# A change to a kernel

A Trainium2 kernel in raw Bass. Each change is traced through the code before it is run; then its result is given, and at the end why.

## The inputs

From the reference program:

~~~python
D_MODEL = 1024
BATCH = 1
SEQ = 256
DEPTH = 2
HEAD_DIM_ATTN = 64
N_HEADS_SB = 8
N_HEADS_DIL = 8
WIDTH_SB = N_HEADS_SB * HEAD_DIM_ATTN
WIDTH_DIL = N_HEADS_DIL * HEAD_DIM_ATTN
ATTN_WIDTH = WIDTH_SB + WIDTH_DIL
DIL_CONFIGS = ((128, 1), (512, 4), (2048, 16))
Q_BLOCK = 128
NUM_BUCKETS = 32
MAX_DISTANCE = 2048
N_HEADS_MLSTM = 8
HEAD_DIM_MLSTM = D_MODEL // N_HEADS_MLSTM
MLSTM_WIDTH = N_HEADS_MLSTM * HEAD_DIM_MLSTM
MLSTM_CHUNK = 128
CONV_WIDTH = 4
FORGET_BIAS_LO = 3.0
FORGET_BIAS_HI = 6.0
D_FF = 2816
N_EVEN = (DEPTH + 1) // 2
N_ODD = DEPTH // 2
EPS = 1e-6
CONV_WIDTH_2 = 512
CONV_KSIZE = 3
ATTN_HEADS = 8
HEAD_DIM = 64
ATTN_WIDTH_2 = ATTN_HEADS * HEAD_DIM
IDX_HEADS = 8
IDX_DIM = 64
INDEX_TOPK = 256
ROPE_THETA = 10000.0
POOL_WINDOWS = (2, 4, 8, 16)
POOL_GROUPS = 4
POOL_WIDTH = 512
POOL_GROUP_DIM = POOL_WIDTH // POOL_GROUPS
N_BRANCHES = 3
RMS_EPS = 1e-6
_drawn_inputs = setup_inputs
def setup_inputs(seed=0):
    out = dict(first_inputs(seed))
    for name, value in second_inputs(seed + 1).items():
        if name != "x":
            out[name + "_2"] = value
    return out
def setup_inputs(seed=0):
    import zlib
    import numpy as np
    out = dict(_drawn_inputs(seed))
    spreads = {}
    factors = {'mlstm_head_g': 4.692, 'q_norm_g_2': 8.0, 'k_norm_g_2': 8.0, 'pool_scale_2': 3.069}
    for name, (base, spread) in spreads.items():
        noise = np.random.default_rng([zlib.crc32(name.encode()), seed]).standard_normal(out[name].shape)
        drawn = base * np.exp(spread * noise) if base else spread * noise
        out[name] = jnp.asarray(drawn.astype(out[name].dtype))
    for name, factor in factors.items():
        out[name] = (out[name] * factor).astype(out[name].dtype)
    return out
~~~

## The kernel

This version passes the check below. Parts that the changes do not touch are left out, as marked.

~~~python
from contextlib import ExitStack
import numpy as np
import concourse.bass as bass
from concourse import mybir
F32 = mybir.dt.float32
F32R = mybir.dt.float32r
U16 = mybir.dt.uint16
ALU = mybir.AluOpType
ACT = mybir.ActivationFunctionType
AX_X = mybir.AxisListType.X
P = 128
SEQ = 256
NTOK = SEQ // P
D = 1024
KD = D // P
# ... lines 16 to 19 left out
COLS = 512
SLOT = KD * COLS
GU = COLS // 2
NGU = DFF // GU
DOWN = (4, 4, 6, 8)
HEADS = 8
DH = 64
# ... lines 27 to 31 left out
assert sum(DOWN) == KF and NGU * GU == DFF
class At:
    def __init__(self):
        self.chunk = self.block = self.group = self.row = 0
# ... lines 36 to 42 stand in the diff
    log_b = exact + (np.log(d / np.float32(exact)) / np.float32(np.log(max_distance / exact))
                     * np.float32(num_buckets - exact)).astype(np.int32)
# ... lines 45 to 90 left out
def program(nc, x, norm_g, ffn_w_gate, ffn_w_up, ffn_w_down, attn_w_in, attn_w_out, rel_bias,
# ... lines 92 to 100 left out
    sbuf_at = {}
    def sb(name, shape, dt=F32, offset=None):
        size = int(np.prod(shape[1:])) * 4
        if offset is None and size >= 4 * ROW:
            top[0] = whole_rows(top[0])
        sbuf_at[name] = top[0] if offset is None else offset
        t = nc.alloc_sbuf_tensor_at(name, list(shape), dt, offset=top[0] if offset is None else offset)
        if offset is None:
            top[0] += (size + 31) // 32 * 32
        return t
    def sem(name):
        return ctx.enter_context(nc.semaphore(name))
    with ctx:
        CW = sb("CW", [P, 2 * HEADS, 4])
# ... lines 115 to 120 left out
        XH = sb("XH", [P, KD, SEQ], F32R)
        XL = sb("XL", [P, KD, SEQ], F32R)
        XN = sb("XN", [P, NTOK, D])
        G = sb("G", [P, 2, D])
        ST = sb("ST", [P, NTOK, COLS])
        SIDE = sb("SIDE", [P, NTOK, GU])
# ... lines 127 to 130 left out
        QZ = sb("QZ", [P, 2, HEADS, SEQ], offset=o)
        AH = sb("AH", [P, 4, SEQ], F32R, offset=o)
        AL = sb("AL", [P, 4, SEQ], F32R, offset=o + 4 * SEQ * 4)
        o += 2 * HEADS * SEQ * 4
        KT = sb("KT", [P, 2, HEADS // 2, SEQ], offset=o)
        o += HEADS * SEQ * 4
        VS = sb("VS", [P, 2, NTOK, HEADS, DH + 1], offset=o)
# ... lines 138 to 143 stand in the diff
        o += 2 * HEADS * SEQ * 4
        VA = sb("VA", [P, NTOK, HEADS, P + 1], offset=o)
        o += NTOK * HEADS * (P + 1) * 4
        SO = sb("SO", [P, NTOK, D], offset=o)
        o += NTOK * D * 4
        KN = sb("KN", [P, HEADS, P], offset=o)
        o += HEADS * P * 4
        CA = sb("CA", [P, HEADS, P + 1], offset=o)
# ... lines 152 to 193 left out
        RX = sb("RX", [P, 2])
# ... lines 195 to 213 left out
        PLANES = sb("PLANES", [P, NTOK, 2, GU], U16, offset=units_at + 6 * P * 4)
        TURNED = sb("TURNED", [P, NTOK, 2, 2, P], U16, offset=units_at + 7680)
        HID = sb("HID", [P, 2, SEQ], offset=units_at + 7680 + 2048)
# ... lines 217 to 222 stand in the diff
        GWH = sb("GWH", [P, KD, 2 * HEADS], F32R, offset=units_at + 6 * SEQ * 4 + KD * 2 * HEADS * 4)
        GWL = sb("GWL", [P, KD, 2 * HEADS], F32R, offset=units_at + 6 * SEQ * 4 + 2 * KD * 2 * HEADS * 4)
        MH = sb("MH", [P, 4, SEQ], F32R, offset=units_at)
        ML = sb("ML", [P, 4, SEQ], F32R, offset=units_at + 2 * 2 * SEQ * 4)
# ... lines 227 to 229 left out
        RELU = sb("RELU", [P, 2, 3 * P], offset=sbuf_at["BH"])
        IS = sb("IS", [P, 2, 3 * P], offset=sbuf_at["BL"])
# ... lines 232 to 259 left out
        ACC = ctx.enter_context(nc.psum_tensor("ACC", [P, 4, COLS], F32))
        ZB = ctx.enter_context(nc.psum_tensor("ZB", [P, COLS], F32))
        OB = ctx.enter_context(nc.psum_tensor("OB", [P, COLS], F32))
        TB = [ctx.enter_context(nc.psum_tensor(f"TB{i}", [P, COLS], F32)) for i in range(2)]
# ... lines 264 to 273 left out
        blocks_used = sem("blocks_used")
        groups_ready = sem("groups_ready")
        groups_hi = sem("groups_hi")
        groups_used = sem("groups_used")
# ... lines 278 to 312 left out
        mixed = sem("mixed")
# ... lines 314 to 322 left out
        planes_made = sem("planes_made")
        hidden_turned = sem("hidden_turned")
# ... lines 325 to 330 stand in the diff
        tables_loaded = sem("tables_loaded")
        pool_w_loaded = sem("pool_w_loaded")
# ... lines 333 to 346 left out
        after = CT[:, C_AFTER:C_AFTER + P]
        later = CT[:, C_LATER:C_LATER + P]
        one = CT[:, C_ONE:C_ONE + 1]
        rows = []
# ... lines 351 to 390 left out
        for s, slot in enumerate((21, 22, 23, 24, 25, 27, 28, 29, 30, 32)):
# ... lines 392 to 395 left out
        task(45, "merged")
        def attn_order():
            at_step, order = {}, []
            def place(q, *step):
                at_step.setdefault(q, []).append(step)
            for j in range(1, 6):
# ... lines 402 to 413 stand in the diff
                                    (12, "taken")):
                    place(q + delay + (2 if u == 0 and delay > 8 else 0), name, u)
            for u in (8, 9):
                q = 2 * KD * 5 + 6 + 5 * (u - 8)
                for delay, name in ((0, "scores"), (2, "logits"), (3, "weights")):
                    place(q + delay, name, u)
            q = 2 * KD * 5
            place(q + 9, "mixed", 0)
            place(q + 12, "turn", 8)
            place(q + 13, "masked", 8)
            place(q + 13, "mixed", 1)
            place(q + 15, "turn", 9)
            place(q + 15, "scores", 10)
            place(q + 15, "masked", 9)
            place(q + 15, "logits", 10)
# ... lines 429 to 437 left out
            for n in range(2 * KD):
                if n in weigh:
                    order += [("weigh", weigh[n]), ("taken", weigh[n])]
                if n in turn:
                    order += [("turn", turn[n]), ("masked", turn[n])]
                if n in scores:
                    order += [("scores", scores[n]), ("logits", scores[n]), ("weights", scores[n])]
                order += more.get(n, [])
# ... lines 446 to 451 left out
        for name, *of in ATTN:
            for g in range({"staged": 2, "turn": 1, "mixed": 1}.get(name, 0)):
                ATTN_GROUP[name, *of, g] = len(ATTN_GROUP)
# ... lines 455 to 460 stand in the diff
                at_step.setdefault(q, []).append(step)
            for j in range(1, 8):
# ... lines 463 to 466 left out
                if j < 7 and not scored:
                    place(q + 1, "hi", j + 1, 0)
# ... lines 469 to 480 stand in the diff
                    place(q + 4, "lo", j + 1, 0)
                    place(q + 8, "lo", j + 1, 1)
# ... lines 483 to 485 left out
            for delay, name in ((0, "gates"), (2, "turned"), (5, "forget"), (6, "sums"), (8, "by_head"), (12, "by_token"), (14, "exps")):
                place(q + delay, name)
            for half, q in ((0, 3 * 2 * KD), (1, 6 * 2 * KD)):
                for i in range(4):
# ... lines 490 to 494 left out
                    place(q + 11 + 2 * i, "taken", h)
# ... lines 496 to 536 left out
        MLSTM_GROUP = {}
# ... lines 538 to 558 left out
        block = ctx.enter_context(nc.Block())
        @block.sync
        def _(sp):
            at = At()
            def load(chunk, slot, wait, dst_src):
                if wait is not None:
                    sp.wait_ge(lo_ready, 2 * wait)
                for dst, src in dst_src:
                    sp.dma_start(dst, src).then_inc(raw_ready[slot], 16)
            def load_x(tok):
                sp.dma_start(X[:, tok, :], x[0].rearrange("(t p) d -> p t d", p=P)[:, tok, :]).then_inc(x_loaded[tok], 16)
            def tiles(slot, k, n):
                return RAW[:, slot, 0:k * n].rearrange("p (k n) -> p k n", k=k)
            def load_cols(w, k0, k, col, n):
                c = at.chunk
                dst = tiles(c % 2, k, n)
                src = w.rearrange("(k p) n -> p k n", p=P)[:, k0:k0 + k, col:col + n]
# ... lines 576 to 579 left out
            def ffn(layer, which):
# ... lines 581 to 588 left out
                def gate_up_parts():
                    dst = tiles(0, KD, COLS)
                    for q in range(FIRST_PARTS):
                        ks = slice(q * FIRST_K, (q + 1) * FIRST_K)
                        landed = first_loaded[q] if q < FIRST_PARTS - 1 else raw_ready[0]
                        sp.dma_start(dst[:, ks, 0:GU], wg[:, ks, 0:GU]).then_inc(landed, 16)
                        sp.dma_start(dst[:, ks, GU:COLS], wu[:, ks, 0:GU]).then_inc(landed, 16)
                        if q == 1:
                            load_x(1)
                def gate_up_halves():
                    dst = tiles(1, KD, COLS)
                    for half in range(2):
                        ks = slice(half * KD // 2, (half + 1) * KD // 2)
                        landed = raw_ready[1] if half else second_loaded
                        sp.dma_start(dst[:, ks, 0:GU], wg[:, ks, GU:2 * GU]).then_inc(landed, 16)
                        sp.dma_start(dst[:, ks, GU:COLS], wu[:, ks, GU:2 * GU]).then_inc(landed, 16)
                def turn():
                    sp.wait_ge(planes_made, at.hidden + 1)
                    if at.hidden:
                        sp.wait_ge(hidden_merged, at.hidden)
                    sp.dma_start_transpose(TURNED[:, :, :, :, :].rearrange("p t b k n -> p (t b k) n"),
                                           PLANES[:, :, :, :].rearrange("p t b f -> p (t b f)")).then_inc(hidden_turned, 16)
                    at.hidden += 1
                for j in range(NGU):
# ... lines 613 to 617 left out
                    elif c == 1:
# ... lines 619 to 622 left out
                for half in range(2):
                    k0 = 0
                    for q, k in enumerate(DOWN):
                        if half == 0 and q < LAG:
# ... lines 627 to 641 stand in the diff
            def mix2(layer):
                mgate = branch = out_half = 0
                for kind in ORDER:
                    if kind == "mgate":
                        gate = BRANCHES[mgate // 2][1]
                        load_cols(w_in_2[layer], 0, KD, W2["mgate"] + gate * D + (mgate % 2) * COLS, COLS)
                        mgate += 1
                    elif kind == "branch":
                        load_cols(BRANCHES[branch // 2][0][layer], 0, 4, (branch % 2) * COLS, COLS)
                        branch += 1
                    elif kind == "out":
                        load_cols(w_o_2[layer], 0, KD, out_half * COLS, COLS)
                        out_half += 1
                    elif kind == "ik_iw":
                        c, half = at.chunk, COLS // 2
                        dst = tiles(c % 2, KD, half + IKW)
                        src = w_in_2[layer].rearrange("(k p) n -> p k n", p=P)
# ... lines 659 to 663 left out
            sp.dma_start(CT[:, 0:P], c_tiles[:, 0:P]).then_inc(ident_loaded, 16)
# ... lines 665 to 667 left out
            for tok in range(NTOK):
                for half in range(2):
                    cols = slice(half * COLS, (half + 1) * COLS)
                    sp.wait_ge(x_ready, x_value(len(stages), tok, half))
                    sp.dma_start(out[0].rearrange("(t p) d -> p t d", p=P)[:, tok, cols], X[:, tok, cols]).then_inc(out_stored, 16)
            sp.wait_ge(out_stored, 16 * NTOK * 2)
        @block.tensor
        def _(pe):
            at = At()
            def by_kind(bank, xh, xl, wh, wl, chunk, k, tok, fresh):
                t = slice(tok * P, (tok + 1) * P)
                def of(x, w, part, start=False, stop=False):
# ... lines 680 to 838 left out
            def ffn(layer, which):
                c0, b0 = at.chunk, at.block
# ... lines 841 to 858 left out
            def staged(j_groups, used, b, of=ST):
# ... lines 860 to 862 left out
            def projections(n_staged, n_more, hooks=(), first=True, between0=None):
                c0, b0 = at.chunk, at.block
# ... lines 865 to 892 left out
            def attn(layer):
# ... lines 894 to 901 left out
                c0, b0, u0 = at.chunk, at.block, at.unit
# ... lines 903 to 1109 left out
            def mix2(layer):
# ... lines 1111 to 1131 left out
                def index(h):
                    if h == 0:
                        pe.wait_ge(index_key_ready, layer + 1)
                        pe.wait_ge(groups_used, at.group + 1)
                    if at.index >= 2:
                        pe.wait_ge(relu_ready, at.index - 1)
                    head_scores(KT2[halves(h), 1, h // 2, :], IKT[halves(h), :], (ZB, OB)[h % 2][:, 0:3 * P]).then_inc(index_z_ready, 1)
                    at.index += 1
# ... lines 1140 to 1190 left out
                def merged(half):
# ... lines 1192 to 1201 left out
                tasks = dict(ik=ik, q=lambda: roped(mid[0]), k=lambda: roped(mid[1]), iq=lambda: roped(ST),
# ... lines 1203 to 1205 left out
                             index=index, unit=unit, select=lambda tok, part: None, split=lambda branch: None,
# ... lines 1207 to 1231 left out
        def _(act):
# ... lines 1233 to 1312 left out
            def ffn(layer, which, next_size):
                prenorm(FULL)
                c0, b0, h0 = at.chunk, at.block, at.hidden
                def hidden_high(merged, at_k):
                    act.wait_ge(hidden_merged, merged)
                    nc.scalar.activation(HH[:, at_k, :], HID[:, :, :], ACT.Copy).then_inc(hidden_hi, 1)
# ... lines 1319 to 1346 left out
            def stage_block(j):
                if j > 0:
                    act.wait_ge(groups_ready, at.group)
                for tok in range(NTOK):
                    block_ready(tok, at.chunk, at.block)
                    ins = nc.scalar.activation(ST[:, tok, :], ACC[:, (at.block % 2) * 2 + tok, :], ACT.Copy,
                                               scale=RX[:, tok:tok + 1])
                ins.then_inc(blocks_used, 1)
            def out_product():
                c = at.chunk + 2
                at.front += 1
                def next_hi(part):
# ... lines 1359 to 1362 left out
                    nc.scalar.activation(WH[:, c % 2, cols], RAW[:, c % 2, cols], ACT.Copy).then_inc(hi_ready, 1)
# ... lines 1364 to 1381 left out
            def attn(layer, next_size):
# ... lines 1383 to 1385 left out
                c0, b0, u0, g0 = at.chunk, at.block, at.unit, at.group + 1
                staged_before = {1: 0, 3: 1, 4: 3}
                def evacuate(j, tok):
                    block_ready(tok, c0 + j, b0 + j)
                    src = ACC[:, pair(b0 + j) + tok, :]
                    if j in (2, 5):
# ... lines 1392 to 1398 stand in the diff
                        ins.then_inc(blocks_used, 1)
                def hi(j, half):
# ... lines 1401 to 1403 left out
                    cols = slice(half * SLOT // 2, (half + 1) * SLOT // 2)
                    nc.scalar.activation(WH[:, c % 2, cols], RAW[:, c % 2, cols], ACT.Copy).then_inc(hi_ready, 1)
                def broken(u):
# ... lines 1407 to 1412 left out
                    if u >= 2:
                        act.wait_ge(logits_ready, u0 + u - 1)
                        act.wait_ge(groups_ready, g0 + ATTN_GROUP["turn", u - 2, 0] + 1)
                    nc.scalar.activation(UA[:, u % 2, :], z, ACT.Sigmoid, scale=-1.0).then_inc(left_ready, 1)
                    nc.scalar.activation(UW[:, u % 2, :], z, ACT.Sigmoid).then_inc(taken_ready, 1)
                def weights(u):
# ... lines 1419 to 1421 left out
                    act.wait_ge(groups_ready, g0 + ATTN_GROUP["turn", u - 2, 0] + 1)
                    softmax_exp(u, UL[:, u % 2, :], scale=-1.0)
                def taken(u):
# ... lines 1425 to 1428 left out
                    nc.scalar.activation(XN[:, :, u * DH:(u + 1) * DH], o[:, :, 0:DH], ACT.Copy).then_inc(o_used, 1)
# ... lines 1430 to 1440 left out
                at.group = g0 + len(ATTN_GROUP)
# ... lines 1442 to 1444 left out
            def mlstm(layer, next_size):
                def gate_hi():
                    act.wait_ge(gate_weights, 16)
                    nc.scalar.activation(GWH[:, :, :], GWR[:, :, :], ACT.Copy).then_inc(gate_weights_hi, 1)
# ... lines 1449 to 1452 left out
                c0, b0, u0, g0 = at.chunk, at.block, at.unit, at.group
                staged_before = {1: 0, 3: 1, 4: 3}
                def evacuate(j, tok):
                    block_ready(tok, c0 + j, b0 + j)
# ... lines 1457 to 1463 stand in the diff
                        ins = nc.scalar.activation(VA[:, tok, 4 * (j // 5):4 * (j // 5) + 4, 0:P],
                                                   src.rearrange("p (h e) -> p h e", e=P), ACT.Copy, scale=scale)
                    else:
                        ins = nc.scalar.activation(SO[:, tok, (j - 6) * COLS:(j - 5) * COLS], src, ACT.Sigmoid, scale=scale)
                    if tok:
                        ins.then_inc(blocks_used, 1)
                def hi(j, half):
                    c = c0 + j
                    act.wait_ge(raw_ready[c % 2], raw_value(c))
                    act.wait_ge(weights_used, c)
# ... lines 1474 to 1491 stand in the diff
                    act.wait_ge(gates_pe, 1)
                    nc.scalar.activation(DT[0:2 * HEADS, 0, :], ZB[0:2 * HEADS, 0:SEQ], ACT.Copy).then_inc(gates_act, 1)
                def softplus():
# ... lines 1495 to 1497 left out
                    nc.scalar.activation(LS[:, :, :], LS[:, :, :], ACT.Exp, scale=-1.0).then_inc(exp_ready, 1)
                    act.wait_ge(exp_ready, at.ln)
                    nc.scalar.activation(LS[:, :, :], LS[:, :, :], ACT.Ln, bias=1.0).then_inc(gates_act, 1)
                def exps():
                    act.wait_ge(gates_dve, 4)
                    nc.scalar.activation(MUH[:, :], MU[:, :], ACT.Copy).then_inc(largest_hi, 1)
                    act.wait_ge(gates_dve, 5)
                    nc.scalar.activation(EX[:, :], EA[:, :], ACT.Exp).then_inc(gates_act, 1)
                def keys(half):
                    t = g0 + MLSTM_GROUP["keys", half, 0]
                    act.wait_ge(gates_act, 3)
                    act.wait_ge(groups_ready, t + 1)
# ... lines 1510 to 1513 left out
                def states(s):
                    t = g0 + MLSTM_GROUP["states", s, 0]
                    h, n = STATE_HEADS[s][0], len(STATE_HEADS[s])
                    act.wait_ge(groups_ready, t + 1)
                    nc.scalar.activation(CA[:, h:h + n, :].rearrange("p h e -> p (h e)"),
                                         TB[t % 2][:, 0:n * (P + 1)], ACT.Copy).then_inc(groups_used, 1)
# ... lines 1520 to 1530 left out
                def taken(h):
                    act.wait_ge(o_ready, u0 + h + 1)
                    o = (ZB, OB)[h % 2][:, 0:2 * (P + 1)].rearrange("p (i e) -> p i e", i=2)
                    nc.scalar.activation(XN[:, :, h * P:(h + 1) * P], o[:, :, 0:P], ACT.Copy).then_inc(ho_ready, 1)
# ... lines 1535 to 1545 left out
                steps = dict(evacuate=evacuate, hi=hi, tap=first_tap, silu=silu, gates=gates, turned=softplus, exps=exps, keys=keys, states=states, decay=decay,
                             taken=taken, squared=squared, mixed=mixed_hi)
# ... lines 1548 to 1555 left out
            def mix2(layer, next_size):
# ... lines 1557 to 1559 left out
                def index(h):
                    at.index += 1
                    act.wait_ge(index_z_ready, at.index)
                    if at.index > 2:
                        act.wait_ge(index_summed, at.index - 2)
                    nc.scalar.activation(RELU[:, h % 2, :], (ZB, OB)[h % 2][:, 0:3 * P], ACT.Relu, scale=(DH * HEADS) ** -0.5).then_inc(relu_ready, 1)
# ... lines 1566 to 1601 left out
                def queries():
                    for g in range(2):
                        act.wait_ge(groups_ready, at.group + 1)
                        src = TB[at.group % 2][:, :].rearrange("p (k n) -> p k n", k=2)
                        for odd in range(2):
                            rows = slice(DH * odd, DH * odd + DH)
                            ins = nc.scalar.activation(QZ2[rows, 4 * g + odd:4 * g + 4:2, :], src[rows, :, :], ACT.Copy, scale=DH ** -0.5)
                        ins.then_inc(groups_used, 1)
                        at.group += 1
# ... lines 1611 to 1632 left out
                for b, kind in enumerate(ORDER):
# ... lines 1634 to 1644 left out
                    if kind in ("q", "k", "iq"):
                        if kind != "iq":
                            act.wait_ge(rope_done, at.staged)
                            for tok in range(NTOK):
                                block_ready(tok, at.chunk, at.block)
                                nc.scalar.activation(SQ[:, tok, :], ACC[:, (at.block % 2) * 2 + tok, :], ACT.Square,
                                                     scale=RX[:, tok:tok + 1])
                        at.staged += 2 if kind == "iq" else 1
                        take_out(QS, ACT.Copy)
                    elif kind in ("ik_iw", "v"):
                        half = COLS // 2
                        heads = slice(HEADS // 2, HEADS) if kind == "ik_iw" else slice(0, HEADS // 2)
                        for tok in range(NTOK):
                            block_ready(tok, at.chunk, at.block)
                            src = ACC[:, (at.block % 2) * 2 + tok, :]
                            if kind == "ik_iw":
                                nc.scalar.activation(XN[:, tok, COLS:COLS + IKW], src[:, half:half + IKW], ACT.Copy,
                                                     scale=RX[:, tok:tok + 1])
# ... lines 1663 to 1673 left out
                    elif kind == "mgate":
                        act.wait_ge(blocks_used, at.block + 1)
                        act.wait_ge(groups_ready, at.group)
# ... lines 1677 to 1680 left out
            def softmax_exp(u, z=None, scale=1.0):
                z = ACC[:, u % 2, 0:3 * P] if z is None else z
                nc.scalar.activation(UW[:, u % 2, 0:P], z[:, 0:P], ACT.Exp, bias=NM[:, u % 2, 0:1], scale=scale)
                nc.scalar.activation(UW[:, u % 2, P:3 * P], z[:, P:3 * P], ACT.Exp,
                                     bias=NM[:, u % 2, 1:2], scale=scale).then_inc(w_ready, 1)
# ... lines 1686 to 1689 left out
        def _(pool):
# ... lines 1691 to 1696 left out
            def load_row(r):
                if r < len(rows):
                    pool.dma_start(G[:, r % 2, :], rows[r].partition_broadcast(P)).then_inc(row_loaded[r % 2], 16)
# ... lines 1700 to 1718 left out
            def constants():
# ... lines 1720 to 1729 left out
                pool.dma_start(CW[:, :, :], conv_taps).then_inc(small_loaded, 16)
                pool.dma_start(BG[:, :], mlstm_b_gates[0].partition_broadcast(P)).then_inc(small_loaded, 16)
            def ffn(layer, which):
# ... lines 1733 to 1736 left out
                for j in range(NGU):
                    pool.wait_ge(blocks_used, at.block + j + 2)
                    for b in range(2):
                        made = nc.gpsimd.tensor_copy(PLANES[:, :, b, :], halves_of_st[:, :, :, b])
                    made.then_inc(planes_made, 1)
                    at.hidden += 1
                    pool.wait_ge(hidden_turned, 16 * at.hidden)
                    if at.hidden > 1:
                        pool.wait_ge(hidden_lo, at.hidden - 1)
                    for b in range(2):
                        merged = nc.gpsimd.tensor_copy(halves_of_hid[:, :, :, :, b], TURNED[:, :, b, :, :].rearrange("p t k n -> p k t n"))
                    merged.then_inc(hidden_merged, 1)
# ... lines 1749 to 1754 stand in the diff
                at.rsqrt += 1
                pool.wait_ge(rsqrts, at.rsqrt)
                nc.gpsimd.memset(QZ[DH:P, :, 0::2, :], 0.0).then_inc(queries_zeroed, 1)
                pool.wait_ge(queries_zeroed, 1)
                nc.gpsimd.memset(QZ[0:DH, :, 1::2, :], 0.0).then_inc(queries_zeroed, 1)
                pool.wait_ge(queries_zeroed, 2)
                pool.wait_ge(bias_rows, 1)
# ... lines 1762 to 1774 stand in the diff
                    step(nc.gpsimd.tensor_scalar(HQ[:, :, hs], HQ[:, :, hs], 1.0 / P, EPS, ALU.mult, ALU.add))
                    nc.gpsimd.tensor_tensor(HF[:, :, hs], HQ[:, :, hs], HALF16[:, 0:NTOK * 4].rearrange("p (t h) -> p t h", t=NTOK),
# ... lines 1777 to 1809 left out
        def _(dve):
            at = At()
            def split_lo(c, slot, size):
                k, n = size
                for part, (lo, hi) in enumerate(((0, k // 2 * n), (k // 2 * n, k * n))):
                    dve.wait_ge(hi_ready, 2 * c + (part + 1))
                    nc.vector.tensor_tensor(WL[:, slot, lo:hi], RAW[:, slot, lo:hi],
                                            WH[:, slot, lo:hi].bitcast(F32), ALU.subtract).then_inc(lo_ready, 1)
# ... lines 1818 to 1918 left out
            def ffn(layer, which, next_size):
                prenorm()
                c0, b0, h0 = at.chunk, at.block, at.hidden
# ... lines 1922 to 1981 left out
            def attn(layer, next_size):
                nc.vector.memset(VS[:, :, :, :, DH:DH + 1], 1.0)
                prenorm()
                dve.wait_ge(groups_ready, at.group + 1)
                nc.vector.tensor_copy(BROW[:, :], TB[at.group % 2][0:HEADS, 0:3 * P]).then_inc(bias_rows, 1)
# ... lines 1987 to 1989 left out
                c0, u0, g0 = at.chunk, at.unit, at.group + 1
                def lo(j, half):
                    c = c0 + j
                    dve.wait_ge(hi_ready, 2 * c + half + 1)
                    cols = slice(half * SLOT // 2, (half + 1) * SLOT // 2)
                    nc.vector.tensor_tensor(WL[:, c % 2, cols], RAW[:, c % 2, cols], WH[:, c % 2, cols].bitcast(F32),
                                            ALU.subtract).then_inc(lo_ready, 1)
                def staged(j):
# ... lines 1998 to 2012 stand in the diff
                        dve.wait_ge(z_ready, u0 + u + 1)
                        dve.wait_ge(w_ready, u0 + u - 1)
                        if u == HEADS:
                            dve.wait_ge(bias_ready, 16)
                        for i, (lo, hi) in enumerate(((0, P), (P, 3 * P))):
                            ins = nc.vector.tensor_tensor_reduce(l[:, lo:hi], z[:, lo:hi], BT[:, u - HEADS, 0:hi - lo][:, ::-1], -1.0, -2 * NEG,
# ... lines 2019 to 2030 left out
                def masked(u):
                    t = g0 + ATTN_GROUP["turn", u, 0]
                    dve.wait_ge(groups_ready, t + 1)
                    if u >= 2:
                        dve.wait_ge(o_ready, u0 + u - 1)
                    nc.vector.tensor_tensor(UT[:, u % 2, :], TB[t % 2][:, 0:3 * P],
                                            past_t if u < HEADS else count_t, ALU.mult).then_inc(groups_used, 1)
                def taken(u):
# ... lines 2039 to 2042 left out
                    dst = XN[:, :, u * DH:(u + 1) * DH]
                    softmax_output(u, o, dst)
                def mixed_lo(g):
                    t = g0 + ATTN_GROUP["mixed", g, 0]
                    hi, lo = (AH, AL) if g < 2 else (XH, XL)
# ... lines 2048 to 2054 stand in the diff
                at.unit += 2 * HEADS
                at.group = g0 + len(ATTN_GROUP)
# ... lines 2057 to 2059 left out
            def mlstm(layer, next_size):
# ... lines 2061 to 2072 left out
                c0, b0, u0, g0 = at.chunk, at.block, at.unit, at.group
                H = HEADS
                def lo(j, half):
                    c = c0 + j
                    dve.wait_ge(hi_ready, 2 * c + half + 1)
                    cols = slice(half * SLOT // 2, (half + 1) * SLOT // 2)
# ... lines 2079 to 2096 stand in the diff
                        ins = nc.vector.scalar_tensor_tensor(GT[:, tok, :], OB[:, tok * 2 * H:(tok + 1) * 2 * H],
                                                             RX[:, tok:tok + 1], BG[:, :], ALU.mult, ALU.add)
# ... lines 2099 to 2103 left out
                def sums():
                    dve.wait_ge(gates_pe, 3)
                    src = OB[:, 4 * H:6 * H].rearrange("p (t h) -> p t h", t=2)
                    nc.vector.tensor_copy(BC[:, :, :], src)
                    nc.vector.tensor_tensor(VV[:, :, :], GT[:, :, 0:H], src, ALU.subtract).then_inc(gates_dve, 1)
# ... lines 2109 to 2141 left out
                def gated(half):
                    dve.wait_ge(gain_used, half + 1)
                    dve.wait_ge(blocks_used, b0 + 8 + half)
                    for pair_of in range(2):
                        cols = slice((2 * half + pair_of) * 2 * P, (2 * half + pair_of + 1) * 2 * P)
                        nc.vector.tensor_tensor(XN[:, :, cols], XN[:, :, cols], SO[:, :, cols], ALU.mult).then_inc(mixed, 1)
                def normed(half):
# ... lines 2149 to 2152 left out
                    for c in range(NTOK):
                        first = (2 + c) * H + 4 * half
# ... lines 2155 to 2173 left out
                def mixed_lo(g):
                    t = g0 + MLSTM_GROUP["mixed", g, 0]
                    hi, lo = (MH, ML) if g < 2 else (XH, XL)
# ... lines 2177 to 2179 left out
                parts = dict(lo=lo, conv=other_taps, turned=turned, forget=forget, sums=sums, by_head=by_head, by_token=by_token, exps=exps, weighted=weighted,
# ... lines 2181 to 2189 left out
            def mix2(layer, next_size):
# ... lines 2191 to 2225 left out
                def rotate(kind):
# ... lines 2227 to 2229 left out
                    elif kind == "ik_iw":
                        of = XN[:, :, COLS:]
# ... lines 2232 to 2236 left out
                b0 = at.block
# ... lines 2238 to 2242 left out
                def index(h):
                    at.index += 1
                    dve.wait_ge(relu_ready, at.index)
                    if h:
                        dve.wait_ge(index_summed, at.index - 1)
                    for tok, lo, hi in tiles:
                        r, s, w = RELU[:, h % 2, lo:hi], scores[:, lo:hi], IW[:, tok, h:h + 1]
                        if h == 0:
                            ins = nc.vector.tensor_scalar(s, r, w, None, ALU.mult)
                        else:
                            ins = nc.vector.scalar_tensor_tensor(s, r, w, s, ALU.mult, ALU.add)
                    ins.then_inc(index_summed, 1)
                def select(tok, part):
                    rounds = TOPK // 16
                    _, lo, hi = tiles[tok]
# ... lines 2258 to 2262 left out
                    for i in range(part * rounds, (part + 1) * rounds):
                        src = w if i else s
# ... lines 2265 to 2294 left out
                def conv_in():
                    for g in range(2):
                        dve.wait_ge(groups_ready, at.group + 1)
                        for tap in range(TAPS_2 - 1, -1, -1):
                            shift = TAPS_2 - 1 - tap
                            for kk in range(2):
                                tile = 2 * g + kk
                                src = TB[at.group % 2][:, kk * SEQ:(kk + 1) * SEQ - shift]
# ... lines 2303 to 2435 left out
~~~

## The check

Each version is built for the chip and then run in the instruction-level simulator with its race detector on. The run must end, and the outputs must be finite and agree with the reference within bounds. A version can fail by a data race, a semaphore race, a deadlock, NaN or inf, wrong values, a read of memory that it has not written, or a refusal by the build. The simulator fills memory that was never written with NaN and refuses most reads of bytes that still belong to an earlier tile. The race detector takes semaphore waits and drains, with what follows from them, as order. Queue order serves between TensorE's matmuls and transposes, except in the row-tile case below; on another engine it does not order a compute instruction's write after an earlier compute instruction's read, whatever the distance. It also counts as data races, when nothing orders them, two engines on one PSUM bank and 32-partition quadrant, reads included; two matmuls from different row tiles of one tiling mode into one bank and quadrant; and two Pool instructions in which different Q7 cores both read or both write the same 16 partitions, the cores being counted from each operand's start partition. A wait on an engine's compute instruction covers its earlier compute instructions. Most reads of SBUF or PSUM bytes last written under another tensor's name are refused, padding included.

## Change 1, to the kernel above

~~~diff
--- before.py
+++ after.py
@@ -36,7 +36,7 @@
         self.square = self.rsqrt = self.stage = self.gains_used = self.front = 0
         self.unit = self.ln = self.silu = self.rounded = 0
         self.staged = self.index = self.head_norm = self.side = self.branch = 0
-        self.hidden = 0
+        self.hidden = self.turned = 0
 def relative_bucket(dist, num_buckets=32, max_distance=2048):
     exact = num_buckets // 2
     d = np.maximum(dist, 1).astype(np.float32)
@@ -138,6 +138,8 @@
         o += 2 * NTOK * HEADS * (DH + 1) * 4
         BT = sb("BT", [P, HEADS, SEQ], offset=o)
         o += HEADS * SEQ * 4
+        attn_spare = (o + 31) // 32 * 32
+        o = attn_spare + 2 * SEQ * 4
         assert o <= top[0]
         o = arena
         QK = sb("QK", [P, 2 * HEADS, SEQ], offset=o)
@@ -217,6 +219,13 @@
         halves_of_st = ST[:, :, 0:GU].bitcast(U16).rearrange("p t (f b) -> p t f b", b=2)
         halves_of_hid = HID[:, :, :].bitcast(U16).rearrange("p k (t n b) -> p k t n b", t=NTOK, b=2)
         YC = sb("YC", [P, 2, 2 * SEQ], offset=units_at)
+        STAGED_SHAPE = [P, NTOK, 2, GU]
+        STAGED_PLANES = [sb(f"SP{g}", STAGED_SHAPE, U16, offset=sbuf_at["XN"] + g * D * 4 + COLS * 4) for g in range(2)]
+        last_of_ca = (sbuf_at["CA"] + HEADS // 2 * (P + 1) * 4 + 31) // 32 * 32
+        ATTN_TURNED = [sb(f"AT{g}", STAGED_SHAPE, U16, offset=at) for g, at in enumerate((attn_spare, sbuf_at["SIDE"]))]
+        MLSTM_TURNED = [sb(f"MT{g}", STAGED_SHAPE, U16, offset=at)
+                        for g, at in enumerate((sbuf_at["KN"] + HEADS // 2 * P * 4, last_of_ca))]
+        halves_of_all_st = ST[:, :, :].bitcast(U16).rearrange("p t (f b) -> p t f b", b=2)
         DT = sb("DT", [P, 2, SEQ], offset=units_at + 2 * 2 * SEQ * 4)
         small_at = [units_at + 4 * 2 * SEQ * 4]
         GWR = sb("GWR", [P, KD, 2 * HEADS], offset=units_at + 6 * SEQ * 4)
@@ -325,6 +334,11 @@
         hidden_merged = sem("hidden_merged")
         hidden_hi = sem("hidden_hi")
         hidden_lo = sem("hidden_lo")
+        staged_planes = sem("staged_planes")
+        staged_turned = [sem(f"staged_turned{g}") for g in range(2)]
+        staged_merged = sem("staged_merged")
+        staged_filtered = sem("staged_filtered")
+        queries_scaled = sem("queries_scaled")
         rope_done = sem("rope_done")
         head_sums = sem("head_sums")
         head_rsqrts = sem("head_rsqrts")
@@ -402,12 +416,14 @@
                 q = 2 * KD * j
                 place(q, "evacuate", j - 1, 1)
                 place(q + 1, "hi", j + 1, 0)
-                if j - 1 in (0, 1, 3, 4):
+                if j - 1 in (1, 4):
                     place(q + 2, "staged", j - 1)
                 place(q + 3, "hi", j + 1, 1)
                 place(q + 4, "lo", j + 1, 0)
                 place(q + 8, "lo", j + 1, 1)
                 place(q + 9, "evacuate", j, 0)
+            for side in range(2):
+                place(2 * KD * (3 * side + 1) + 17, "queries", side)
             for u in range(HEADS):
                 q = 2 * KD * 2 + 5 + 6 * u
                 for delay, name in ((0, "scores"), (3, "logits"), (5, "weights"), (7, "turn"), (8, "masked"), (11, "weigh"),
@@ -455,6 +471,8 @@
         MLSTM_COLS = (0, 2, 4, 1, 3, 5, 6, 7)
         CONVOLVED = (0, 1, 4, 5, 2, 3, 6, 7)
         STAGED = (0, 1, 3, 4)
+        STAGED_BY_DMA = (0, 3)
+        MERGED_TAPS = (0, 1, 4, 5)
         def mlstm_order():
             at_step, order = {}, []
             def place(q, *step):
@@ -469,12 +487,14 @@
                     place(q + 3, "hi", j + 1, 1)
                 if j - 1 in STAGED:
                     n = 2 * STAGED.index(j - 1)
-                    first, second, taken, last = {1: (9, 13, 17, 19), 4: (5, 10, 7, 17), 5: (5, 10, 7, 17)}.get(j, (5, 10, 7, 13))
-                    place(q + 2, "staged", j - 1)
-                    place(q + 2, "tap", n)
-                    place(q + 4, "tap", n + 1)
+                    by_dma = j - 1 in STAGED_BY_DMA
+                    tap, first, taken, tap2, second, last = (13, 15, 17, 17, 19, 20) if by_dma else (5, 8, 10, 7, 12, 15 if j == 2 else 17)
+                    if not by_dma:
+                        place(q + 2, "staged", j - 1)
+                    place(q + tap, "tap", n)
                     place(q + first, "conv", n)
                     place(q + taken, "silu", n)
+                    place(q + tap2, "tap", n + 1)
                     place(q + second, "conv", n + 1)
                     place(q + last, "silu", n + 1)
                 if j < 7 and not scored:
@@ -627,15 +647,27 @@
                             turn()
                         load_cols(ffn_w_down[layer, which], k0, k, half * COLS, COLS)
                         k0 += k
+            def turn_staged(turned):
+                for g in range(2):
+                    sp.wait_ge(staged_planes, 2 * at.turned + g + 1)
+                    sp.dma_start_transpose(turned[g][:, :, :, :].rearrange("p t b (k n) -> p (t b k) n", k=2),
+                                           STAGED_PLANES[g][:, :, :, :].rearrange("p t b f -> p (t b f)")).then_inc(staged_turned[g], 16)
+                at.turned += 1
             def attn(layer):
                 for col in range(6):
+                    if col == 4:
+                        turn_staged(ATTN_TURNED)
                     load_cols(attn_w_in[layer], 0, KD, col * COLS, COLS)
                 for half in range(2):
+                    if half == 1:
+                        turn_staged(ATTN_TURNED)
                     load_cols(attn_w_out[layer], 0, KD, half * COLS, COLS)
             def mlstm(layer):
                 sp.dma_start(GWR[:, :, :], mlstm_w_in[0].rearrange("(k p) n -> p k n", p=P)[:, :, 4 * D:4 * D + 2 * HEADS])\
                     .then_inc(gate_weights, 16)
-                for j in MLSTM_COLS:
+                for n, j in enumerate(MLSTM_COLS):
+                    if n in (4, 7):
+                        turn_staged(MLSTM_TURNED)
                     load_cols(mlstm_w_in[0], 0, KD, j * COLS, COLS)
                 for half in range(2):
                     load_cols(mlstm_w_out[0], 0, KD, half * COLS, COLS)
@@ -1392,7 +1424,9 @@
                         ins = nc.scalar.activation(VS[:, j // 3, tok, :, 0:DH], src.rearrange("p (h e) -> p h e", e=DH),
                                                    ACT.Copy, scale=RX[:, tok:tok + 1])
                     else:
-                        if tok == 0 and j:
+                        if tok == 0 and j in (1, 4):
+                            act.wait_ge(staged_planes, 2 if j == 1 else 4)
+                        elif tok == 0 and j:
                             act.wait_ge(groups_ready, g0 + ATTN_GROUP["staged", staged_before[j], 1] + 1)
                         ins = nc.scalar.activation(ST[:, tok, :], src, ACT.Copy, scale=RX[:, tok:tok + 1])
                     if tok:
@@ -1457,7 +1491,9 @@
                     src = ACC[:, pair(b0 + j) + tok, :]
                     scale = RX[:, tok:tok + 1]
                     if j in STAGED:
-                        if tok == 0 and j:
+                        if tok == 0 and j in (1, 4):
+                            act.wait_ge(staged_planes, 6 if j == 1 else 8)
+                        elif tok == 0 and j:
                             act.wait_ge(groups_ready, g0 + MLSTM_GROUP["staged", staged_before[j], 1] + 1)
                         ins = nc.scalar.activation(ST[:, tok, :], src, ACT.Copy, scale=scale)
                     elif j in (2, 5):
@@ -1474,18 +1510,24 @@
                     cols = slice(half * SLOT // 2, (half + 1) * SLOT // 2)
                     nc.scalar.activation(WH[:, c % 2, cols], RAW[:, c % 2, cols], ACT.Copy).then_inc(hi_ready, 1)
                 def first_tap(n):
-                    t = g0 + MLSTM_GROUP["staged", STAGED[n // 2], n % 2]
-                    act.wait_ge(groups_ready, t + 1)
+                    if n in MERGED_TAPS:
+                        act.wait_ge(staged_merged, 5 + MERGED_TAPS.index(n))
+                    else:
+                        t = g0 + MLSTM_GROUP["staged", STAGED[n // 2], n % 2]
+                        act.wait_ge(groups_ready, t + 1)
                     if n >= 2:
                         act.wait_ge(silus, n - 1)
                     for kk in range(2):
                         i = 2 * CONVOLVED[n] + kk
-                        ins = nc.scalar.activation(YC[:, n % 2, kk * SEQ:(kk + 1) * SEQ], TB[t % 2][:, kk * SEQ:(kk + 1) * SEQ],
-                                                   ACT.Copy, scale=CW[:, i, 3:4])
+                        src = QK[:, i, :] if n in MERGED_TAPS else TB[t % 2][:, kk * SEQ:(kk + 1) * SEQ]
+                        ins = nc.scalar.activation(YC[:, n % 2, kk * SEQ:(kk + 1) * SEQ], src, ACT.Copy, scale=CW[:, i, 3:4])
                     ins.then_inc(tapped, 1)
                 def silu(n):
                     i = CONVOLVED[n]
-                    act.wait_ge(groups_used, g0 + MLSTM_GROUP["staged", STAGED[n // 2], n % 2] + 2)
+                    if n in MERGED_TAPS:
+                        act.wait_ge(staged_filtered, MERGED_TAPS.index(n) + 1)
+                    else:
+                        act.wait_ge(groups_used, g0 + MLSTM_GROUP["staged", STAGED[n // 2], n % 2] + 2)
                     nc.scalar.activation(QK[:, 2 * i:2 * i + 2, :].rearrange("p k n -> p (k n)"), YC[:, n % 2, :], ACT.Silu)\
                         .then_inc(silus, 1)
                 def gates():
@@ -1749,6 +1791,20 @@
                 rsqrt_of_sum(0.5)
                 at.block += BLOCKS["ffn"]
                 row_used()
+            def turn_staged(taken_out, turned, merged_to):
+                pool.wait_ge(blocks_used, taken_out)
+                for g in range(2):
+                    for b in range(2):
+                        made = nc.gpsimd.tensor_copy(STAGED_PLANES[g][:, :, b, :], halves_of_all_st[:, :, g * GU:(g + 1) * GU, b])
+                    made.then_inc(staged_planes, 1)
+                at.turned += 1
+                to = merged_to.bitcast(U16).rearrange("p k (t n b) -> p k t n b", t=NTOK, b=2)
+                for g in range(2):
+                    pool.wait_ge(staged_turned[g], 16 * at.turned)
+                    for b in range(2):
+                        of = turned[g][:, :, b, :].rearrange("p t (k n) -> p k t n", k=2)
+                        merged = nc.gpsimd.tensor_copy(to[:, 2 * g:2 * g + 2, :, :, b], of)
+                    merged.then_inc(staged_merged, 1)
             def attn(layer):
                 pool.wait_ge(blocks_used, at.block + 1)
                 rsqrt_of_x()
@@ -1762,13 +1818,18 @@
                 pool.dma_start(bias_dram, BROW[:, :]).then_inc(bias_stored, 16)
                 pool.wait_ge(bias_stored, 16)
                 pool.dma_start(BT[:, :, :], bias_by_query).then_inc(bias_ready, 16)
+                turn_staged(at.block + 2, ATTN_TURNED, KT[:, 0])
+                turn_staged(at.block + 5, ATTN_TURNED, KT[:, 1])
                 rsqrt_of_sum(1.0, True)
                 at.block += BLOCKS["attn"]
                 row_used()
             def mlstm(layer):
+                b0 = at.block
                 at.block += BLOCKS["mlstm"]
                 rsqrt_of_x()
                 at.rsqrt += 1
+                turn_staged(b0 + 2, MLSTM_TURNED, QK[:, 0:4])
+                turn_staged(b0 + 5, MLSTM_TURNED, QK[:, 4:8])
                 for half in range(2):
                     hs = slice(4 * half, 4 * half + 4)
                     pool.wait_ge(heads_ready, half + 1)
@@ -1998,15 +2059,18 @@
                     for g in range(2):
                         t = g0 + ATTN_GROUP["staged", j, g]
                         dve.wait_ge(groups_ready, t + 1)
+                        if g == 0:
+                            dve.wait_ge(queries_scaled, j // 3 + 1)
                         src = TB[t % 2][:, :].rearrange("p (k n) -> p k n", k=2)
-                        if j in (0, 3):
-                            for odd in range(2):
-                                rows = slice(DH * odd, DH * odd + DH)
-                                ins = nc.vector.tensor_scalar(QZ[rows, j // 3, 4 * g + odd:4 * g + 4:2, :], src[rows, :, :], DH ** -0.5, None,
-                                                              ALU.mult)
-                        else:
-                            ins = nc.vector.tensor_copy(KT[:, j // 3, 2 * g:2 * g + 2, :], src)
-                        ins.then_inc(groups_used, 1)
+                        nc.vector.tensor_copy(KT[:, j // 3, 2 * g:2 * g + 2, :], src).then_inc(groups_used, 1)
+                def queries(side):
+                    for g in range(2):
+                        dve.wait_ge(staged_merged, 2 * side + g + 1)
+                        for odd in range(2):
+                            rows = slice(DH * odd, DH * odd + DH)
+                            ins = nc.vector.tensor_scalar(QZ[rows, side, 4 * g + odd:4 * g + 4:2, :], KT[rows, side, 2 * g:2 * g + 2, :],
+                                                          DH ** -0.5, None, ALU.mult)
+                    ins.then_inc(queries_scaled, 1)
                 def logits(u):
                     z, l = ZB[:, 0:3 * P], UL[:, u % 2, :]
                     if u >= HEADS:
@@ -2048,7 +2112,7 @@
                     group_lo(t % 2, at.rounded + 1, lo[:, 2 * g:2 * g + 2, :].rearrange("p k n -> p (k n)"),
                              hi[:, 2 * g:2 * g + 2, :].rearrange("p k n -> p (k n)"))
                     at.rounded += 1
-                parts = dict(lo=lo, staged=staged, logits=logits, masked=masked, taken=taken, mixed=mixed_lo)
+                parts = dict(lo=lo, staged=staged, queries=queries, logits=logits, masked=masked, taken=taken, mixed=mixed_lo)
                 for s in ATTN:
                     if s[0] in parts:
                         parts[s[0]](*s[1:])
@@ -2079,18 +2143,22 @@
                     nc.vector.tensor_tensor(WL[:, c % 2, cols], RAW[:, c % 2, cols], WH[:, c % 2, cols].bitcast(F32),
                                             ALU.subtract).then_inc(lo_ready, 1)
                 def other_taps(n):
-                    t = g0 + MLSTM_GROUP["staged", STAGED[n // 2], n % 2]
+                    if n not in MERGED_TAPS:
+                        t = g0 + MLSTM_GROUP["staged", STAGED[n // 2], n % 2]
                     dve.wait_ge(tapped, n + 1)
                     for tap in range(2, -1, -1):
                         shift = 3 - tap
                         for kk in range(2):
-                            src = TB[t % 2][:, kk * SEQ:(kk + 1) * SEQ - shift]
+                            if n in MERGED_TAPS:
+                                src = QK[:, 2 * CONVOLVED[n] + kk, 0:SEQ - shift]
+                            else:
+                                src = TB[t % 2][:, kk * SEQ:(kk + 1) * SEQ - shift]
                             dst = YC[:, n % 2, kk * SEQ + shift:(kk + 1) * SEQ]
                             w = CW[:, 2 * CONVOLVED[n] + kk, tap:tap + 1]
                             ins = nc.vector.scalar_tensor_tensor(dst, src, w, dst, ALU.mult, ALU.add)
                         if tap:
                             step(ins)
-                    ins.then_inc(groups_used, 1)
+                    ins.then_inc(staged_filtered if n in MERGED_TAPS else groups_used, 1)
                 def turned():
                     dve.wait_ge(gates_pe, 2)
                     for tok in range(NTOK):
~~~

### Trace

1. The hunks in order:
 - `At` gains `turned`.
 - 2048 bytes, `attn_spare`, are placed behind `BT`, under `assert o <= top[0]`.
 - U16 tensors `SP0/1` are laid over `XN`; `AT0/1` over the spare and `SIDE`; `MT0/1` over `KN` and `CA`.
 - Six new semaphores are added.
 - The attention order drops "staged" for blocks 0 and 3 and gains "queries".
 - The mLSTM order retimes taps, conv and silu.
 - Sync issues transposes before chosen loads.
 - ACT `evacuate`, `first_tap` and `silu` change their waits and sources.
 - Pool gains `turn_staged`.
 - DVE `staged` is cut down, `queries` is new, and `other_taps` reads `QK` for n in (0,1,4,5).

2. Sizes. `STAGED_SHAPE` is 2·2·256·2 = 2048 bytes.
 - `SP{g}` sits at `XN + 4096g + 2048`, the last 512 columns of token g, and ends with that row.
 - `AT1` exactly equals `SIDE` (2·256·4).
 - `MT0` is the last 2048 bytes of `KN` (4096).
 - `CA` is 4128 bytes. From `QK`, `CA` lies 16384+8256+8192+4096 = 36928 bytes on, a multiple of 32. With a 32-aligned arena, `last_of_ca` is +2080 and 2080+2048 = 4128, so it ends flush.
 - The attention arena becomes 16384+8192+8320+8192+2048 = 43136. The value of `top[0]` is left out, so the assert cannot be totalled.

3. Transpose shapes. The source is `p (t b f)`, [128,1024]; the destination is `p (t b k) n`, [128,8,128]. Block t·4+b·2+k lands with token n on the free axis. Pool reads `turned[g][:, :, b, :]` as [P,k,t,n] and writes `to[:, 2g:2g+2, :, :, b]`, [P,2,2,128]. The low and high half-words return to one fp32 word, at k = 2g+kk and token 128t+n. This matches the feed-forward pattern. The DMA page of the Trainium skill asks for 2-byte data, HWDGE, an SBUF destination and 32-byte alignment, all met; it warns about two transposing streams, and all printed transposes are issued from `sp`.

4. Does Pool read `ST` at the right time? In `gated`, `b0 + 8 + half` stands for blocks 6 and 7, so `blocks_used` carries an offset of one. Then `at.block + 2` means block 0 is out and `+ 5` means block 3 is out. Both are right.
 - ACT's next overwrite of `ST` waits `staged_planes` 2, 4, 6 and 8 for attention j=1, j=4 and mLSTM j=1, j=4. Pool adds two per round, giving 2, 4, 6, 8.
 - Block 3 still waits for block 1's PE group, which exists in both orders. Closed.

5. Do the planes overwrite live `XN`? Block 0 out implies its products ended, hence DVE's adds from `XN` into `X` before them.
 - Later writers of columns 512 and up are units 8 and above in attention and heads 4 and above in mLSTM.
 - Attention: DVE has passed `staged_merged >= 4` in `queries(1)` at position 81; unit 8 scores start at 86.
 - mLSTM: ACT has passed `staged_merged >= 8` in `first_tap(5)` at 64+17 = 81; half 1 starts at 96.
 - Pool waited on both `staged_turned` before merging, so the DMA reads are over. The writers cover all those columns under the name `XN` before it is read.

6. `KT` as scratch. Pool writes `KT[:, side]`. `queries` waits `2*side+g+1`: 1, 2, 3, 4. It reads rows 0:64 and 64:128 into heads `4g+odd` and `4g+odd+2`; head = 2(2g+kk)+odd agrees. Start partitions match, and the written halves avoid the two `memset` halves of `QZ`. `staged(1)` and `staged(4)` wait `queries_scaled` 1 and 2 before overwriting `KT`, which closes write-after-read on DVE. Positions are 33 before 34 and 81 before 82. The unit code on PE is left out; because a staged key copy follows its queries, a wait on those key groups also covers `QZ`.

7. mLSTM taps. Attention leaves `staged_merged` at 4. `5 + index` gives 5, 6, 7, 8 for n = 0, 1, 4, 5. `2*CONVOLVED[n]` gives `QK` pairs 0, 2, 4, 6; block 3 is column 1, merged to `QK[:, 4:8]`. Could `silu` overwrite `QK` while it is read? It waits `staged_filtered`; DVE raises that after `tapped`, so ACT's own read and the DVE reads are both finished. `YC` reuse: tap n waits `silus >= n-1`, and positions give silu0 33, silu1 36, tap2 37, tap3 39. Closed.

8. `MT0` and `MT1` against `keys` and `states`. Half 0 uses `KN` heads 0–3, bytes below 2048, and `CA` heads 0–3, bytes below 2064. The contents of `STATE_HEADS` are left out. Heads 4–7 belong to half 1, after ACT passed merged 8. The DMA starts only after block 0 or 3 is out.

9. Cycles. Attention Sync: the load of column 3 needs only lo of chunk 1; the first turn needs block 0 evacuated, at position 16. DVE reaches `queries(0)` at 33 after lo(2) at 20 and 24. The second turn follows the load of output half 0, which needs lo(4) at 52 and 56, before 81. mLSTM: the load at n=6 needs lo(4), 57 and 60; the turn before n=7 needs block 3, at 64; tap 4 is at 77. Pool is then held from half 0's `heads_ready` work until the second merge, but that merge needs only evacuation 3 and Sync. No cycle appears in the printed lines.

10. The `TB` groups. mLSTM conv moves to 40, 44 and 88, 92. Users of `TB` near 82–92 stand in left-out lines, so their order cannot be settled. The printed group counts are regenerated from the order, and `silu` keeps its `+ 2` for the PE groups.

11. Forecast: no fault follows from the printed lines. The riskiest new access is the transposes' reads of planes inside `XN`, closed by `staged_turned`, then `staged_merged` 4 and 8, before later `XN` writes. The residual doubts are the arena assert and the hidden group order.

Verdict before the run: it passes the check (chance of passing: 77 in 100).

### Result

The version passed the check. It also gave the right result on a Trainium2 chip.

## Why change 1 passed

A near version failed with a data race:

~~~text
RaceCondition: Single-core race (core 0)
WRITE(KT_67) without proper synchronization with prior op READ(KT_67) which is DVE instruction #122, but this WRITE is only synchronized with DVE instructions through #120.
Prior Instruction I-9861 : DVE TensorScalarPtr wait:S[staged_merged]>=1 out=[dt.float32@QZ_64_set:[[4096, 64], [512, 2], [1, 256]]] in=[dt.float32@KT_67_set:[[2048, 64], [1, 512]], 0.125] op0=AluOpType.mult reverse0=False op1=AluOpType.bypass reverse1=False apply_transpose=False is_tensor_scalar_addr=False is_scalar_tensor_tensor=False is_tensor_tensor_scan=False negate_second_output=False 
[cut]
~~~

From that version to this one:

~~~diff
--- before.py
+++ after.py
@@ -339,4 +339,5 @@
         staged_merged = sem("staged_merged")
         staged_filtered = sem("staged_filtered")
+        queries_scaled = sem("queries_scaled")
         rope_done = sem("rope_done")
         head_sums = sem("head_sums")
@@ -2059,4 +2060,6 @@
                         t = g0 + ATTN_GROUP["staged", j, g]
                         dve.wait_ge(groups_ready, t + 1)
+                        if g == 0:
+                            dve.wait_ge(queries_scaled, j // 3 + 1)
                         src = TB[t % 2][:, :].rearrange("p (k n) -> p k n", k=2)
                         nc.vector.tensor_copy(KT[:, j // 3, 2 * g:2 * g + 2, :], src).then_inc(groups_used, 1)
@@ -2066,6 +2069,7 @@
                         for odd in range(2):
                             rows = slice(DH * odd, DH * odd + DH)
-                            nc.vector.tensor_scalar(QZ[rows, side, 4 * g + odd:4 * g + 4:2, :], KT[rows, side, 2 * g:2 * g + 2, :],
-                                                    DH ** -0.5, None, ALU.mult)
+                            ins = nc.vector.tensor_scalar(QZ[rows, side, 4 * g + odd:4 * g + 4:2, :], KT[rows, side, 2 * g:2 * g + 2, :],
+                                                          DH ** -0.5, None, ALU.mult)
+                    ins.then_inc(queries_scaled, 1)
                 def logits(u):
                     z, l = ZB[:, 0:3 * P], UL[:, u % 2, :]
~~~

The easiest place to break is `KT`, which serves first as scratch: Pool merges the queries into `KT[:, 0]`, DVE's `queries(0)` reads them at position 33, and DVE's `staged(1)` writes keys over the same bytes at position 34. By the check's stated rule, queue order on DVE does not order a write after an earlier read. The wait on `groups_ready` covers PE's work, not that read.

The near version's message names the read: a `TensorScalarPtr` with `wait:S[staged_merged]>=1`, scale 0.125, from `KT_67` into `QZ_64`, DVE #122. That is a `tensor_scalar` of `queries(0)` with g = 0. The write is synchronized only with DVE instructions through #120. The printed part of the message does not show the writer; the repair's only new wait stands before the `tensor_copy` into `KT[:, j // 3, 2 * g:2 * g + 2, :]`, and its call with j = 1 writes the bytes that this read takes.

This version puts `ins.then_inc(queries_scaled, 1)` on the last scaling and `dve.wait_ge(queries_scaled, j // 3 + 1)` before the first copy. The values are 1 for j = 1 and 2 for j = 4. A wait on an engine's compute instruction covers its earlier compute instructions, so one increment covers all four reads of a side, and the wait at g = 0 also precedes the copy at g = 1. What the near version does on a chip: not run.

The trace in hindsight. The forecast was right. Step 6 decided it: it names the reuse of `KT` and the `queries_scaled` values 1 and 2, which is where the near version raced. No step's conclusion proved false here, but one clause of step 5 is loose: Pool merges g = 0 before it waits on `staged_turned[1]`, so it is the `staged_merged` values 4 and 8, raised after both waits, that show the DMA reads are over. Recounted and in agreement: the 43136-byte arena, `CA` at 36928 and its end at 4128, positions 33/34 and 81/82, plane counts 2, 4, 6, 8, and tap waits 5 to 8. Left-out lines carried part of several steps, among them the value of `top[0]` in step 2, PE's unit code in step 6, `STATE_HEADS` and the timing of `keys` in step 8, the mLSTM placement of lo(4) in step 9, and the users of `TB` in step 10. Step 9 did not walk the mLSTM turn before n = 4. The pass settles the assert, the group order and the absence of a deadlock for this build.

To carry over. When a change makes a buffer scratch for one DVE step and a later DVE step overwrites it, look for a semaphore that the last reader raises and the writer awaits. The check does not take DVE queue order for a write after a read.
